# A change to a kernel

A Trainium2 kernel in raw Bass. Each change is traced through the code before it is run; then its result is given, and at the end why.

## The inputs

From the reference program:

~~~python
D_MODEL = 1024
BATCH = 1
SEQ = 1024
DEPTH = 1
CHUNK = 64
N_Q_HEADS = 8
N_KV_HEADS = 2
GQA_GROUP = N_Q_HEADS // N_KV_HEADS
HEAD_DIM = 64
ATT_WIDTH = N_Q_HEADS * HEAD_DIM
ATT_KV_WIDTH = N_KV_HEADS * HEAD_DIM
WINDOW = 128
BAND_CHUNKS = WINDOW // CHUNK
ROPE_THETA = 10000.0
DN_HEADS = 4
DN_HEAD_DIM = 128
DN_WIDTH = DN_HEADS * DN_HEAD_DIM
DN_QKV = 3 * DN_WIDTH
CONV_K = 4
D_FF = 4 * D_MODEL
N_BRANCHES = 2
IN_SPLITS = (ATT_WIDTH, ATT_KV_WIDTH, ATT_KV_WIDTH, DN_QKV, DN_HEADS, DN_HEADS, DN_WIDTH, N_BRANCHES * D_MODEL)
IN_COLS = int(sum(IN_SPLITS))
SPLIT_POINTS = tuple(int(v) for v in np.cumsum(IN_SPLITS)[:-1])
DEEPNORM_ALPHA = (2 * DEPTH) ** 0.25
DEEPNORM_BETA = (8 * DEPTH) ** -0.25
LN_EPS = 1e-5
RMS_EPS = 1e-6
kernel_name = "hybrid_swa_sink_gated_deltanet_deepnorm"
_drawn_inputs = setup_inputs
def setup_inputs(seed: int = 0) -> dict:
    key = jax.random.key(seed)
    ks = jax.random.split(key, 16)
    L = DEPTH
    nrm = jax.random.normal
    x = nrm(ks[0], (BATCH, SEQ, D_MODEL), jnp.float32)
    w_in = nrm(ks[1], (L, D_MODEL, IN_COLS), jnp.float32) * D_MODEL ** -0.5
    attn_sink = nrm(ks[2], (L, N_Q_HEADS), jnp.float32) * 0.5
    conv_w = nrm(ks[3], (L, CONV_K, DN_QKV), jnp.float32) * CONV_K ** -0.5
    a_log = jnp.log(jax.random.uniform(ks[4], (L, DN_HEADS), jnp.float32, minval=1.0, maxval=16.0))
    dt = jnp.exp(jax.random.uniform(ks[5], (L, DN_HEADS), jnp.float32, minval=math.log(1e-3), maxval=math.log(1e-1)))
    dt_bias = dt + jnp.log(-jnp.expm1(-dt))
    dn_norm_w = 1.0 + 0.1 * nrm(ks[6], (L, DN_HEAD_DIM), jnp.float32)
    w_branch_attn = nrm(ks[7], (L, ATT_WIDTH, D_MODEL), jnp.float32) * ATT_WIDTH ** -0.5
    w_branch_dn = nrm(ks[8], (L, DN_WIDTH, D_MODEL), jnp.float32) * DN_WIDTH ** -0.5
    w_out = nrm(ks[9], (L, D_MODEL, D_MODEL), jnp.float32) * (D_MODEL ** -0.5) * DEEPNORM_BETA
    ln1_g = 1.0 + 0.1 * nrm(ks[10], (L, D_MODEL), jnp.float32)
    ln1_b = 0.02 * nrm(ks[11], (L, D_MODEL), jnp.float32)
    w_up = nrm(ks[12], (L, D_MODEL, D_FF), jnp.float32) * D_MODEL ** -0.5
    w_down = nrm(ks[13], (L, D_FF, D_MODEL), jnp.float32) * (D_FF ** -0.5) * DEEPNORM_BETA
    ln2_g = 1.0 + 0.1 * nrm(ks[14], (L, D_MODEL), jnp.float32)
    ln2_b = 0.02 * nrm(ks[15], (L, D_MODEL), jnp.float32)
    return {'x': x, 'w_in': w_in, 'attn_sink': attn_sink, 'conv_w': conv_w, 'a_log': a_log, 'dt_bias': dt_bias, 'dn_norm_w': dn_norm_w, 'w_branch_attn': w_branch_attn, 'w_branch_dn': w_branch_dn, 'w_out': w_out, 'ln1_g': ln1_g, 'ln1_b': ln1_b, 'w_up': w_up, 'w_down': w_down, 'ln2_g': ln2_g, 'ln2_b': ln2_b}
def setup_inputs(seed=0):
    import zlib
    import numpy as np
    out = dict(_drawn_inputs(seed))
    spreads = {}
    factors = {'attn_sink': 8.0, 'a_log': 3.564, 'dn_norm_w': 3.307, 'ln1_b': 2.714, 'ln2_b': 2.878}
    for name, (base, spread) in spreads.items():
        noise = np.random.default_rng([zlib.crc32(name.encode()), seed]).standard_normal(out[name].shape)
        drawn = base * np.exp(spread * noise) if base else spread * noise
        out[name] = __import__('jax').numpy.asarray(drawn.astype(out[name].dtype))
    for name, factor in factors.items():
        out[name] = (out[name] * factor).astype(out[name].dtype)
    return out
~~~

## The kernel

This version passes the check below. Parts that the changes do not touch are left out, as marked.

~~~python
from contextlib import ExitStack
import numpy as np
import concourse.bass as bass
from concourse import mybir
F32 = mybir.dt.float32
F32R = mybir.dt.float32r
I32 = mybir.dt.int32
ALU = mybir.AluOpType
ACT = mybir.ActivationFunctionType
AX = mybir.AxisListType.X
P = 128
D = 1024
S = 1024
KT = D // P
NT = S // P
HALF = S // 2
CH = 64
HD = 64
NH = 4
FF = 4 * D
N_DN, N_DZ, N_Q, N_K, N_GATE = 12, 4, 4, 1, 16
B_Q = N_DN
B_K = B_Q + N_Q
B_DZ = B_K + N_K
B_GATE = B_DZ + N_DZ
N_PARK = B_GATE + N_GATE
B_BR = N_PARK
B_OUT = B_BR + KT
B_FFN = B_OUT + KT
NG = FF // (4 * P)
N_BLOCKS = B_FFN + 8 * NG
PAD = CH
AVW = P + 2 * NH
ALPHA = 2.0 ** 0.25
LN_EPS, RMS_EPS = 1e-5, 1e-6
QSCALE = float(P) ** -0.5
SSCALE = float(HD) ** -0.5
BIG = 1e30
MAGIC = float(0x5F3759DF)
G_RAW, G_CUM, G_BETA, G_NBEG, G_EG, G_EGL, G_SDE, G_SDO, G_MASK = 0, 4, 8, 12, 16, 20, 24, 28, 32
NV = 36
C_ID, C_UB, C_MU, C_ML, C_LV, C_ONE = 0, 1, 2, 3, 4, 10
NC = 11
KB = 1024
SLOT_KB = [160, 168, 64, 72, 184, 176, 80, 88]
RING2_KB = [176, 184]
def constants():
# ... lines 48 to 68 left out
def hybrid_block(nc, A, out):
    with ExitStack() as ctx:
        base = 16512
        def at(name, kb, shape, dt=F32, extra=0):
            return nc.alloc_sbuf_tensor_at(name, shape, dt, offset=base + kb * KB + extra)
        def sem(name):
            return ctx.enter_context(nc.semaphore(name))
        park = nc.dram_tensor("park", [N_PARK, P, PAD + S], F32, kind="Internal").ap()
        vpark = nc.dram_tensor("vpark", [PAD + S, P], F32, kind="Internal").ap()
        xh = at("xh", 0, [P, KT, S], F32R)
# ... lines 79 to 141 left out
        acc = at("acc", 0, [P, NT, 2, D])
        hff = at("hff", 0, [P, NT, 2, 2, HALF], F32R)
        x1 = at("x1", 96, [P, NT, 2, KT, P], F32R)
        lngb = at("lngb", 152, [P, 2, D])
        xres = [at(f"xres{t}", 96 + 8 * t, [P, D])[:, :] for t in range(NT - 1)] + [at("xres7", 200, [P, D], extra=512)[:, :]]
        ln2gb = at("ln2gb", 96, [P, 2, D])
        fin = [at(f"fin{i}", 104, [P, D], extra=4096 * i) for i in range(NT)]
        ring2h = [at(f"ring2h{s}", RING2_KB[s], [P, KT, P], F32R) for s in range(2)]
        ring2l = [at(f"ring2l{s}", RING2_KB[s] + 4, [P, KT, P], F32R) for s in range(2)]
        slh = [at(f"slh{s}", SLOT_KB[s], [P, KT, P], F32R) for s in range(8)]
        sll = [at(f"sll{s}", SLOT_KB[s] + 4, [P, KT, P], F32R) for s in range(8)]
        raw = [at(f"raw{s}", 192 + 4 * s, [P, KT * P]) for s in range(2)]
        cst = at("cst", 200, [P, NC, P])
        G = at("G", 200, [P, NT, NV], extra=5632)
# ... lines 156 to 180 left out
        bst = at("bst", 200, [P, NT, 2, 6], extra=4608)
        bmv = at("bmv", 200, [P, NT, 2], extra=4992)
        lva, lrs, lnt, nmr = [at(name, 200, [P, NT], extra=5056 + 32 * i) for i, name in enumerate(("lva", "lrs", "lnt", "nmr"))]
        relu = [at(f"relu{i}", 200, [P, HALF], extra=512 + 2048 * i) for i in range(2)]
        ps = [ctx.enter_context(nc.psum_tensor(f"ps{i}", [P, 512], F32)) for i in range(8)]
# ... lines 186 to 193 left out
        w_raw_in = [sem(f"w_raw_in{i}") for i in range(2)]
        w_hi = sem("w_hi")
        w_ready = sem("w_ready")
        uni_mm = sem("uni_mm")
        uni_out = sem("uni_out")
        x_in = [sem(f"x_in{i}") for i in range(NT)]
# ... lines 200 to 287 left out
        out_used = sem("out_used")
        oz_mm = sem("oz_mm")
        z_ok = sem("z_ok")
        xr_in = [sem(f"xr_in{i}") for i in range(8)]
        gb_in = sem("gb_in")
        zz_ok = sem("zz_ok")
        x1_ok = sem("x1_ok")
        x1t_mm = sem("x1t_mm")
        x1h_ok = sem("x1h_ok")
        x1l_ok = sem("x1l_ok")
        up_mm = sem("up_mm")
        rl_ok = sem("rl_ok")
        hf_ok = sem("hf_ok")
        hh_ok = sem("hh_ok")
        hl_ok = sem("hl_ok")
        dn_mm = sem("dn_mm")
        acc_ok = sem("acc_ok")
        fin_pool = sem("fin_pool")
        fin_dve = sem("fin_dve")
        fin_g = sem("fin_g")
        st_ok = sem("st_ok")
        nrm_ok = sem("nrm_ok")
        g_ok = sem("g_ok")
        w_hi_act = sem("w_hi_act")
        gb2_in = sem("gb2_in")
        res_out = sem("res_out")
# ... lines 314 to 317 left out
        def _(sp):
# ... lines 319 to 412 left out
            for t in range(NT):
# ... lines 414 to 416 left out
                sp.dma_start(xres[t], A["x"][t * P:(t + 1) * P, :]).then_inc(xr_in[t], 16)
            load_w(B_FFN, B_FFN % 2)
            load_w(B_FFN + 1, (B_FFN + 1) % 2)
            for n in range(B_FFN + 2, B_FFN + 8):
                load_w(n, n % 2)
            with sp.Fori(1, NG) as g:
                for j in range(8):
                    load_w(8 * g + (B_FFN + j), (B_FFN + j) % 2)
            sp.wait_ge(up_mm, 8 * NG - 4)
            sp.dma_start(ln2gb[:, :, :], A["ln2"]).then_inc(gb2_in, 16)
            def store(t):
                sp.dma_start(out[t * P:(t + 1) * P, :], fin[t][:, :]).then_inc(res_out, 16)
            for t in range(6):
                if t < 4:
                    sp.wait_ge(fin_pool, t + 1)
                else:
                    sp.wait_ge(fin_dve, t - 3)
                store(t)
            t = NT - 1
            for n in range(2):
                sp.wait_ge(fin_dve, n + 3)
                sp.dma_start(out[t * P:(t + 1) * P, n * 512:(n + 1) * 512], fin[t][:, n * 512:(n + 1) * 512]).then_inc(res_out, 16)
            sp.wait_ge(fin_pool, 5)
            store(6)
# ... lines 441 to 447 left out
        def _(pool):
            def split(m, rawslot, hi, lo, n=None):
# ... lines 450 to 455 left out
                pool.tensor_tensor(lo[:, :, :], src, hi[:, :, :].bitcast(F32), ALU.subtract).then_inc(w_ready, 1)
            def split_lo(rawslot, hi, lo, u):
                src = raw[rawslot][:, :].rearrange("p (k c) -> p k c", k=KT)
                pool.wait_ge(w_hi_act, u + 1)
                pool.tensor_tensor(lo[:, :, :], src, hi[:, :, :].bitcast(F32), ALU.subtract).then_inc(w_ready, 1)
# ... lines 461 to 519 left out
            for j in range(8):
                split_lo((B_FFN + j) % 2, slh[j], sll[j], j)
            with pool.Fori(1, NG) as g:
                for j in range(4):
                    pool.wait_ge(up_mm, 8 * g + (j - 3))
                    split(4 * g + (B_FFN + j) // 2, (B_FFN + j) % 2, slh[j], sll[j], 4 * g + (B_FFN - 4 + j))
                for j in range(4, 8):
                    split_lo((B_FFN + j) % 2, slh[j], sll[j], 4 * g + j)
            pool.wait_ge(gb2_in, 16)
            for i, t in enumerate((0, 1, 2, 3, 6)):
                pool.wait_ge(nrm_ok, t + NT + 1)
                pool.tensor_tensor(fin[t][:, :], fin[t][:, :], ln2gb[:, 0, :], ALU.mult).then_inc(fin_g, 1)
                pool.wait_ge(fin_g, i + 1)
                pool.tensor_tensor(fin[t][:, :], fin[t][:, :], ln2gb[:, 1, :], ALU.add).then_inc(fin_pool, 1)
        @block.scalar
        def _(act):
# ... lines 536 to 728 left out
            def norm(t, dst, base):
                act.wait_ge(st_ok, base + t + 1)
                act.activation(dst, acc[:, t, 0, :], ACT.Identity, bias=nmr[:, t:t + 1], scale=lrs[:, t:t + 1]).then_inc(nrm_ok, 1)
            def x1_hi(t):
                for n in range(2):
                    act.wait_ge(x1t_mm, 2 * t + n + 1)
                    cp(x1[:, t, 0, 4 * n:4 * n + 4, :], hv(ps[4 + 2 * (t % 2) + n])).then_inc(x1h_ok, 1)
            def acc_start(t):
                act.wait_ge(x1_ok, t + 1)
                act.activation(acc[:, t, 0, :], acc[:, t, 1, :], ACT.Copy, scale=ALPHA).then_inc(zz_ok, 1)
            def w_hi_part(g, j):
                if isinstance(g, int) and g == 0:
                    if j < 7:
                        act.wait_ge(out_used, j + 1)
                    else:
                        act.wait_ge(oz_mm, 2 * NT)
                elif j == 4:
                    act.wait_ge(dn_mm, 16 * g)
                n = B_FFN + j
                act.wait_ge(w_raw_in[n % 2], 64 * g + 16 * (n // 2) + 16)
                cp(slh[j][:, :, :], raw[n % 2][:, :].rearrange("p (k c) -> p k c", k=KT)).then_inc(w_hi_act, 1)
            for t in range(4):
                norm(t, acc[:, t, 1, :], 0)
            norm(4, acc[:, 4, 1, :], 0)
            norm(5, acc[:, 5, 1, :], 0)
            x1_hi(0)
            acc_start(0)
            x1_hi(1)
            x1_hi(2)
            w_hi_part(0, 0)
            w_hi_part(0, 1)
            x1_hi(3)
            norm(6, acc[:, 6, 1, :], 0)
            w_hi_part(0, 2)
            w_hi_part(0, 3)
            x1_hi(4)
            norm(7, acc[:, 7, 1, :], 0)
            acc_start(1)
            acc_start(2)
            acc_start(3)
            def ffn_up(g, h, after=None):
                blocks = h == (0 if isinstance(g, int) else 1)
                if blocks:
                    w_hi_part(g, 4)
                    w_hi_part(g, 5)
                for f in range(4):
                    u = 8 * g + (4 * h + f)
                    act.wait_ge(up_mm, u + 1)
                    if not (isinstance(u, int) and u < 2):
                        act.wait_ge(hl_ok, u - 1)
                    act.activation(relu[f % 2][:, :], ps[f][:, :], ACT.Relu).then_inc(rl_ok, 1)
                    act.wait_ge(hf_ok, u + 1)
                    cp(hff[:, 4 * h + f, 1, 0, :], relu[f % 2][:, :]).then_inc(hh_ok, 1)
                    if after:
                        after(f)
                    if blocks and f in (1, 2):
                        w_hi_part(g, 5 + f)
            def rest_hi(f):
                for t in {1: (5, 6), 2: (7,)}.get(f, ()):
                    x1_hi(t)
            act.wait_ge(z_ok, 2 * NT)
            ffn_up(0, 0, rest_hi)
            for t in range(4, NT):
                acc_start(t)
            ffn_up(0, 1)
            with act.Fori(1, NG) as g:
                ffn_up(g, 0)
                ffn_up(g, 1)
            for t in range(NT):
                norm(t, fin[t][:, :], NT)
        @block.vector
        def _(dve):
# ... lines 801 to 1004 left out
            PER = 34
# ... lines 1006 to 1039 left out
            def combine(t):
                dve.wait_ge(xr_in[t], 16)
# ... lines 1042 to 1080 left out
            def ffn_up(g, h, after=None):
                for f in range(4):
                    u = 8 * g + (4 * h + f)
                    dve.wait_ge(rl_ok, u + 1)
                    r = relu[f % 2][:, :]
                    tt(r, r, r, ALU.mult).then_inc(hf_ok, 1)
                    dve.wait_ge(hh_ok, u + 1)
                    tt(hff[:, 4 * h + f, 1, 1, :], r, hff[:, 4 * h + f, 1, 0, :].bitcast(F32), ALU.subtract).then_inc(hl_ok, 1)
                    if after:
                        after(f)
            def add_down(g, h, i):
                t, n = 4 * h + i // 2, i % 2
                if isinstance(g, int) and g == 0 and n == 0:
                    dve.wait_ge(zz_ok, t + 1)
                dve.wait_ge(dn_mm, 16 * g + (8 * h + i + 1))
                a = acc[:, t, 0, n * 512:(n + 1) * 512]
                tt(a, a, ps[4 + i % 4][:, :], ALU.add).then_inc(acc_ok, 1)
            def ffn_down(g, h):
                for i in range(8):
                    add_down(g, h, i)
            def rest_lo(f):
                for t in {1: (5, 6), 2: (7,)}.get(f, ()):
                    x1_lo(t)
            ffn_up(0, 0, rest_lo)
            ffn_up(0, 1)
            ffn_down(0, 0)
            with dve.Fori(1, NG - 1) as g:
                ffn_up(g, 0)
                ffn_down(g - 1, 1)
                ffn_up(g, 1)
                ffn_down(g, 0)
            def stats2(t):
                dve.wait_ge(acc_ok, 16 * (NG - 1) + 2 * t + 2)
                stats(t)
            def scale2(t, cols):
                r = fin[t][:, cols]
                dve.wait_ge(nrm_ok, NT + t + 1)
                if t == 4:
                    dve.wait_ge(gb2_in, 16)
                chain(tt(r, r, ln2gb[:, 0, cols], ALU.mult))
                tt(r, r, ln2gb[:, 1, cols], ALU.add).then_inc(fin_dve, 1)
            ffn_up(NG - 1, 0)
            ffn_down(NG - 2, 1)
            ffn_up(NG - 1, 1)
            for t in range(4):
                add_down(NG - 1, 0, 2 * t)
                add_down(NG - 1, 0, 2 * t + 1)
                stats2(t)
            deviation(0, 4)
            for t in range(4, NT):
                add_down(NG - 1, 1, 2 * t - 8)
                if t == 6:
                    scale2(4, slice(0, D))
                add_down(NG - 1, 1, 2 * t - 7)
                stats2(t)
                if t < 6:
                    deviation(t, t + 1)
            deviation(6, 8)
            scale2(5, slice(0, D))
            scale2(7, slice(0, 512))
            scale2(7, slice(512, D))
        @block.tensor
        def _(pe):
# ... lines 1144 to 1460 left out
            def ffn_up(g, h, after=None):
                for f in range(4):
                    u = 8 * g + (4 * h + f)
                    if h == 0:
                        pe.wait_ge(w_ready, 8 * g + (B_FFN + f + 1))
                    if isinstance(g, int) and g == 0 and h == 0:
                        pe.wait_ge(z_ok, 14 if f < 2 else 16)
                        pe.wait_ge(x1l_ok, 8)
                    else:
                        pe.wait_ge(rl_ok, u - 3)
                    if h == 1 and isinstance(g, int) and g == 0:
                        pe.wait_ge(x1l_ok, 16)
                    for k in range(KT):
                        hs = slice(4 * h, 4 * h + 4)
                        last = three(ps[f][:, :].rearrange("p (t s) -> p t s", t=4), slh[f][:, k, :], sll[f][:, k, :],
                                     x1[:, hs, 0, k, :], x1[:, hs, 1, k, :], k == 0, k == KT - 1)
                    last.then_inc(up_mm, 1)
                    if after:
                        after(f)
            def ffn_down(g, h):
                for i in range(8):
                    t, n = i // 2, i % 2
                    ns = slice(n * 512, (n + 1) * 512)
                    if i == 0:
                        pe.wait_ge(hl_ok, 8 * g + (4 * h + 4))
                    if isinstance(g, int) and g == 0 and h == 0 and i < 4:
                        pe.wait_ge(x1l_ok, 16)
                    else:
                        pe.wait_ge(acc_ok, 16 * g + (8 * h + i - 3))
                    for f in range(4):
                        if h == 0 and i == 0:
                            pe.wait_ge(w_ready, 8 * g + (B_FFN + f + 5))
                        hh = hff[:, 4 * h + f, 1, 0, t * P:(t + 1) * P]
                        hl = hff[:, 4 * h + f, 1, 1, t * P:(t + 1) * P]
                        last = three(ps[4 + i % 4][:, :], hh, hl, wh[4 + f][:, ns], wl[4 + f][:, ns], f == 0, f == 3)
                    last.then_inc(dn_mm, 1)
            def rest_t(f):
                for t in {1: (5, 6), 2: (7,)}.get(f, ()):
                    x1_t(t)
            ffn_up(0, 0, rest_t)
            ffn_up(0, 1)
            ffn_down(0, 0)
            with pe.Fori(1, NG) as g:
                ffn_up(g, 0)
                ffn_down(g - 1, 1)
                ffn_up(g, 1)
                ffn_down(g, 0)
            ffn_down(NG - 1, 1)
_SPLITS = dict(aq=(0, 512), ak=(512, 640), av=(640, 768), dn=(768, 2304), beta=(2304, 2308), da=(2308, 2312), dz=(2312, 2824), gate=(2824, 4872))
def kernel(x, w_in, attn_sink, conv_w, a_log, dt_bias, dn_norm_w, w_branch_attn, w_branch_dn, w_out, ln1_g, ln1_b, w_up, w_down, ln2_g, ln2_b):
# ... lines 1511 to 1517 left out
    cols = np.concatenate([col["dn"], col["aq"][:, pair], col["ak"], col["dz"], col["gate"],
                           np.concatenate([f(w_branch_attn)[0][pair], f(w_branch_dn)[0]], 0)], 1)
    def col_blocks(m):
        return m.reshape(KT, P, -1, P).transpose(2, 1, 0, 3).reshape(-1, P, KT * P)
    up = col_blocks(f(w_up)[0])
    down = f(w_down)[0].reshape(FF // P, P, D)
    ffn = np.concatenate([np.concatenate([up[4 * g:4 * g + 4], down[4 * g:4 * g + 4]]) for g in range(NG)])
    wblk = np.concatenate([col_blocks(cols), f(w_out)[0].reshape(KT, P, D), ffn])
# ... lines 1526 to 1539 left out
    ins = {k: nc.dram_tensor("in_" + k, list(v.shape), mybir.dt.from_np(v.dtype), kind="ExternalInput").ap() for k, v in arrays.items()}
    out = nc.dram_tensor("out_x", [S, D], F32, kind="ExternalOutput").ap()
# ... lines 1542 to 1545 left out
~~~

## The check

Each version is built for the chip and then run in the instruction-level simulator with its race detector on. The run must end, and the outputs must be finite and agree with the reference within bounds. A version can fail by a data race, a semaphore race, a deadlock, NaN or inf, wrong values, a read of memory that it has not written, or a refusal by the build. The simulator fills memory that was never written with NaN and refuses most reads of bytes that still belong to an earlier tile.

## Change 1, to the kernel above

~~~diff
--- before.py
+++ after.py
@@ -28,7 +28,12 @@
 B_OUT = B_BR + KT
 B_FFN = B_OUT + KT
 NG = FF // (4 * P)
-N_BLOCKS = B_FFN + 8 * NG
+NF = FF // P
+NP = NF // 2
+Q_A11, Q_A12, Q_A22, Q_S1, Q_S2, Q_S3, Q_S4, Q_A21 = range(8)
+PASSES = [(Q_A11, "B11"), (Q_S1, "T1"), (Q_S3, "T3"), (Q_S2, "T2"), (Q_A12, "B21"), (Q_S4, "B22"), (Q_A22, "T4")]
+RAW_OF_PASS = ["B11", "B12", "B22", None, "B21", None, None]
+NSR, NTR = 5, 4
 PAD = CH
 AVW = P + 2 * NH
 ALPHA = 2.0 ** 0.25
@@ -44,6 +49,8 @@
 KB = 1024
 SLOT_KB = [160, 168, 64, 72, 184, 176, 80, 88]
 RING2_KB = [176, 184]
+B11_KB = [192, 194, 196, 198] + [64 + 2 * i for i in range(12)]
+Z_KB = [160 + 4 * t for t in range(8)]
 def constants():
     i = np.arange(P)
     same = (i[:, None] // CH) == (i[None, :] // CH)
@@ -75,6 +82,8 @@
             return ctx.enter_context(nc.semaphore(name))
         park = nc.dram_tensor("park", [N_PARK, P, PAD + S], F32, kind="Internal").ap()
         vpark = nc.dram_tensor("vpark", [PAD + S, P], F32, kind="Internal").ap()
+        xpark = nc.dram_tensor("xpark", [NT, P, D], F32, kind="Internal").ap()
+        hpark = nc.dram_tensor("hpark", [NP, P, 7, HALF], F32, kind="Internal").ap()
         xh = at("xh", 0, [P, KT, S], F32R)
         xl = at("xl", 32, [P, KT, S], F32R)
         xraw = at("xraw", 64, [P, KT, S])
@@ -140,12 +149,24 @@
         gtb = [at(f"gtb{q}", 84, [P, S], extra=8192 * q) for q in range(2)]
         mg = at("mg", 0, [P, NT, 2, KT, P], F32R)
         acc = at("acc", 0, [P, NT, 2, D])
-        hff = at("hff", 0, [P, NT, 2, 2, HALF], F32R)
+        hq = [at(f"hq{e}", 16 * e, [P, 8, HALF]) for e in range(2)]
         x1 = at("x1", 96, [P, NT, 2, KT, P], F32R)
         lngb = at("lngb", 152, [P, 2, D])
         xres = [at(f"xres{t}", 96 + 8 * t, [P, D])[:, :] for t in range(NT - 1)] + [at("xres7", 200, [P, D], extra=512)[:, :]]
+        wraw = [at(f"wraw{s_}", SLOT_KB[s_] + 4, [P, KT, P]) for s_ in range(8)]
+        S_KB = [32, 36, 40, 44, 88]
+        sraw = [at(f"sraw{s_}", kb, [P, HALF]) for s_, kb in enumerate(S_KB)]
+        slow = [at(f"slow{s_}", kb, [P, HALF], F32R) for s_, kb in enumerate(S_KB)]
+        shi = [at(f"shi{s_}", kb, [P, HALF], F32R, extra=2048) for s_, kb in enumerate(S_KB)]
+        traw = [at(f"traw{s_}", 48 + 4 * s_, [P, HALF]) for s_ in range(NTR)]
+        tlow = [at(f"tlow{s_}", 48 + 4 * s_, [P, HALF], F32R) for s_ in range(NTR)]
+        thi = [at(f"thi{s_}", 48 + 4 * s_, [P, HALF], F32R, extra=2048) for s_ in range(NTR)]
+        down = {"B11": [at(f"b11_{i}", kb, [P, HALF]) for i, kb in enumerate(B11_KB)],
+                "B12": [at(f"b12_{i}", 2 * i, [P, HALF]) for i in range(NP)],
+                "B22": [at(f"b22_{i}", 96 + 2 * i, [P, HALF]) for i in range(NP)],
+                "B21": [at(f"b21_{i}", 128 + 2 * i, [P, HALF]) for i in range(NP)]}
+        zt = [at(f"zt{t}", kb, [P, D]) for t, kb in enumerate(Z_KB)]
         ln2gb = at("ln2gb", 96, [P, 2, D])
-        fin = [at(f"fin{i}", 104, [P, D], extra=4096 * i) for i in range(NT)]
         ring2h = [at(f"ring2h{s}", RING2_KB[s], [P, KT, P], F32R) for s in range(2)]
         ring2l = [at(f"ring2l{s}", RING2_KB[s] + 4, [P, KT, P], F32R) for s in range(2)]
         slh = [at(f"slh{s}", SLOT_KB[s], [P, KT, P], F32R) for s in range(8)]
@@ -181,7 +202,6 @@
         bst = at("bst", 200, [P, NT, 2, 6], extra=4608)
         bmv = at("bmv", 200, [P, NT, 2], extra=4992)
         lva, lrs, lnt, nmr = [at(name, 200, [P, NT], extra=5056 + 32 * i) for i, name in enumerate(("lva", "lrs", "lnt", "nmr"))]
-        relu = [at(f"relu{i}", 200, [P, HALF], extra=512 + 2048 * i) for i in range(2)]
         ps = [ctx.enter_context(nc.psum_tensor(f"ps{i}", [P, 512], F32)) for i in range(8)]
         A0, A1, T0, C0, C1, O0 = ps[2:8]
         hv = lambda bank: bank[:, :].rearrange("p (h d) -> p h d", h=NH)
@@ -288,27 +308,34 @@
         out_used = sem("out_used")
         oz_mm = sem("oz_mm")
         z_ok = sem("z_ok")
-        xr_in = [sem(f"xr_in{i}") for i in range(8)]
         gb_in = sem("gb_in")
-        zz_ok = sem("zz_ok")
         x1_ok = sem("x1_ok")
         x1t_mm = sem("x1t_mm")
         x1h_ok = sem("x1h_ok")
         x1l_ok = sem("x1l_ok")
+        up_in = [sem(f"up_in{i}") for i in range(8)]
+        up_hi = sem("up_hi")
+        up_w = sem("up_w")
         up_mm = sem("up_mm")
         rl_ok = sem("rl_ok")
-        hf_ok = sem("hf_ok")
-        hh_ok = sem("hh_ok")
-        hl_ok = sem("hl_ok")
-        dn_mm = sem("dn_mm")
-        acc_ok = sem("acc_ok")
-        fin_pool = sem("fin_pool")
-        fin_dve = sem("fin_dve")
-        fin_g = sem("fin_g")
+        hsq_ok = sem("hsq_ok")
+        hs_ok = sem("hs_ok")
+        xp_out = sem("xp_out")
+        h_out = [sem(f"h_out{i}") for i in range(2)]
+        dn_ld = [sem(f"dn_ld{i}") for i in range(NSR)]
+        zx_in = sem("zx_in")
+        sh_ok = sem("sh_ok")
+        th_ok = sem("th_ok")
+        ta_ok = sem("ta_ok")
+        sl_ok = sem("sl_ok")
+        tl_ok = sem("tl_ok")
+        dstep = sem("dstep")
+        dtile = sem("dtile")
+        fl_ok = sem("fl_ok")
+        ln2_ok = sem("ln2_ok")
         st_ok = sem("st_ok")
         nrm_ok = sem("nrm_ok")
         g_ok = sem("g_ok")
-        w_hi_act = sem("w_hi_act")
         gb2_in = sem("gb2_in")
         res_out = sem("res_out")
         cb0_ok = sem("cb0_ok")
@@ -414,30 +441,73 @@
                 if t == NT - 1:
                     sp.wait_ge(mg_l, 2 * KT)
                     sp.dma_start(lngb[:, :, :], A["ln1"]).then_inc(gb_in, 16)
-                sp.dma_start(xres[t], A["x"][t * P:(t + 1) * P, :]).then_inc(xr_in[t], 16)
-            load_w(B_FFN, B_FFN % 2)
-            load_w(B_FFN + 1, (B_FFN + 1) % 2)
-            for n in range(B_FFN + 2, B_FFN + 8):
-                load_w(n, n % 2)
-            with sp.Fori(1, NG) as g:
-                for j in range(8):
-                    load_w(8 * g + (B_FFN + j), (B_FFN + j) % 2)
-            sp.wait_ge(up_mm, 8 * NG - 4)
-            sp.dma_start(ln2gb[:, :, :], A["ln2"]).then_inc(gb2_in, 16)
-            def store(t):
-                sp.dma_start(out[t * P:(t + 1) * P, :], fin[t][:, :]).then_inc(res_out, 16)
+                sp.dma_start(xres[t], A["x"][t * P:(t + 1) * P, :]).then_inc(x_in[t], 16)
+            def store_x1(t):
+                sp.wait_ge(x1_ok, t + 1)
+                sp.dma_start(xpark[t, :, :], acc[:, t, 1, :]).then_inc(xp_out, 16)
+            def load_up(n):
+                j = n % 8
+                if n < 7:
+                    sp.wait_ge(out_used, n + 1)
+                elif n == 7:
+                    sp.wait_ge(oz_mm, 2 * NT)
+                else:
+                    sp.wait_ge(up_mm, 4 * ((n - 8) // 2) + 3 + n % 2)
+                blk = B_FFN + 8 * (n // 4) + n % 4
+                sp.dma_start(wraw[j][:, :, :].rearrange("p k c -> p (k c)"), A["wblk"][blk, :, :]).then_inc(up_in[j], 16)
+            def store_h(q):
+                e = q % 2
+                sp.wait_ge(hsq_ok, 4 * q + 4)
+                sp.dma_start(hpark[q, :, 0:3, :], hq[e][:, 0:3, :]).then_inc(h_out[e], 16)
+                sp.wait_ge(hs_ok, q + 1)
+                sp.dma_start(hpark[q, :, 3:7, :], hq[e][:, 3:7, :]).then_inc(h_out[e], 16)
             for t in range(6):
-                if t < 4:
-                    sp.wait_ge(fin_pool, t + 1)
-                else:
-                    sp.wait_ge(fin_dve, t - 3)
-                store(t)
+                store_x1(t)
+            for n in range(4):
+                load_up(n)
+            store_x1(6)
+            for n in range(4, 8):
+                load_up(n)
+            store_x1(7)
+            for q in range(NP):
+                for n in (2 * q + 8, 2 * q + 9):
+                    if n < NF:
+                        load_up(n)
+                store_h(q)
+            def down_block(kind, i):
+                f, half = 2 * i + (kind[1] == "2"), int(kind[2]) - 1
+                return A["wblk"][B_FFN + 8 * (f // 4) + 4 + f % 4, :, half * HALF:(half + 1) * HALF]
+            def load_step(n):
+                j, i = divmod(n, NP)
+                kind, s = RAW_OF_PASS[j], n % NSR
+                if n == 4:
+                    sp.wait_ge(up_mm, 4 * NP)
+                if n >= NSR:
+                    sp.wait_ge(dstep, n - NSR + 1)
+                if n < NP:
+                    sp.wait_ge(h_out[i % 2], 32 * (i // 2 + 1))
+                if n == NP:
+                    sp.wait_ge(h_out[0], 16 * NP)
+                    sp.wait_ge(h_out[1], 16 * NP)
+                sp.dma_start(sraw[s][:, :], hpark[i, :, PASSES[j][0], :]).then_inc(dn_ld[s], 16)
+                if kind is not None:
+                    sp.dma_start(down[kind][i][:, :], down_block(kind, i)).then_inc(dn_ld[s], 16)
+            for n in range(7 * NP):
+                load_step(n)
+                if n == NP - 3:
+                    sp.wait_ge(xp_out, 16 * NT)
+                    for t in range(NT):
+                        sp.dma_start(zt[t][:, :], xpark[t, :, :]).then_inc(zx_in, 16)
+                if n == 6 * NP + NSR:
+                    sp.wait_ge(dstep, 6 * NP)
+                    sp.dma_start(ln2gb[:, :, :], A["ln2"]).then_inc(gb2_in, 16)
+            for t in range(NT - 1):
+                sp.wait_ge(ln2_ok, 2 * t + 2)
+                sp.dma_start(out[t * P:(t + 1) * P, :], zt[t][:, :]).then_inc(res_out, 16)
             t = NT - 1
             for n in range(2):
-                sp.wait_ge(fin_dve, n + 3)
-                sp.dma_start(out[t * P:(t + 1) * P, n * 512:(n + 1) * 512], fin[t][:, n * 512:(n + 1) * 512]).then_inc(res_out, 16)
-            sp.wait_ge(fin_pool, 5)
-            store(6)
+                sp.wait_ge(ln2_ok, 2 * t + n + 1)
+                sp.dma_start(out[t * P:(t + 1) * P, n * 512:(n + 1) * 512], zt[t][:, n * 512:(n + 1) * 512]).then_inc(res_out, 16)
             sp.wait_ge(res_out, 16 * (NT + 1))
             for q in range(2):
                 sp.wait_ge(dn_out[q], 8 * N_DN)
@@ -453,10 +523,6 @@
                 src = raw[rawslot][:, :].rearrange("p (k c) -> p k c", k=KT)
                 pool.tensor_copy(hi[:, :, :], src).then_inc(w_hi, 1)
                 pool.wait_ge(w_hi, n + 1)
-                pool.tensor_tensor(lo[:, :, :], src, hi[:, :, :].bitcast(F32), ALU.subtract).then_inc(w_ready, 1)
-            def split_lo(rawslot, hi, lo, u):
-                src = raw[rawslot][:, :].rearrange("p (k c) -> p k c", k=KT)
-                pool.wait_ge(w_hi_act, u + 1)
                 pool.tensor_tensor(lo[:, :, :], src, hi[:, :, :].bitcast(F32), ALU.subtract).then_inc(w_ready, 1)
             split(0, 0, ring2h[0], ring2l[0])
             split(0, 1, ring2h[1], ring2l[1])
@@ -517,20 +583,6 @@
             for t in range(4):
                 pool.wait_ge(g_ok, t + 1)
                 pool.tensor_tensor(acc[:, t, 1, :], acc[:, t, 1, :], lngb[:, 1, :], ALU.add).then_inc(x1_ok, 1)
-            for j in range(8):
-                split_lo((B_FFN + j) % 2, slh[j], sll[j], j)
-            with pool.Fori(1, NG) as g:
-                for j in range(4):
-                    pool.wait_ge(up_mm, 8 * g + (j - 3))
-                    split(4 * g + (B_FFN + j) // 2, (B_FFN + j) % 2, slh[j], sll[j], 4 * g + (B_FFN - 4 + j))
-                for j in range(4, 8):
-                    split_lo((B_FFN + j) % 2, slh[j], sll[j], 4 * g + j)
-            pool.wait_ge(gb2_in, 16)
-            for i, t in enumerate((0, 1, 2, 3, 6)):
-                pool.wait_ge(nrm_ok, t + NT + 1)
-                pool.tensor_tensor(fin[t][:, :], fin[t][:, :], ln2gb[:, 0, :], ALU.mult).then_inc(fin_g, 1)
-                pool.wait_ge(fin_g, i + 1)
-                pool.tensor_tensor(fin[t][:, :], fin[t][:, :], ln2gb[:, 1, :], ALU.add).then_inc(fin_pool, 1)
         @block.scalar
         def _(act):
             cp = lambda o_, i_: act.activation(o_, i_, ACT.Copy)
@@ -726,76 +778,65 @@
                 for h in range(2):
                     act.wait_ge(mg_a, 2 * c + h + 1)
                     cp(mg[:, 4 * h:4 * h + 4, 0, c, :], gta[q][:, h * HALF:(h + 1) * HALF].rearrange("p (t s) -> p t s", t=4)).then_inc(mg_h, 1)
-            def norm(t, dst, base):
-                act.wait_ge(st_ok, base + t + 1)
-                act.activation(dst, acc[:, t, 0, :], ACT.Identity, bias=nmr[:, t:t + 1], scale=lrs[:, t:t + 1]).then_inc(nrm_ok, 1)
+            def norm(t):
+                act.wait_ge(st_ok, t + 1)
+                act.activation(acc[:, t, 1, :], acc[:, t, 0, :], ACT.Identity, bias=nmr[:, t:t + 1], scale=lrs[:, t:t + 1]).then_inc(nrm_ok, 1)
             def x1_hi(t):
                 for n in range(2):
                     act.wait_ge(x1t_mm, 2 * t + n + 1)
                     cp(x1[:, t, 0, 4 * n:4 * n + 4, :], hv(ps[4 + 2 * (t % 2) + n])).then_inc(x1h_ok, 1)
-            def acc_start(t):
-                act.wait_ge(x1_ok, t + 1)
-                act.activation(acc[:, t, 0, :], acc[:, t, 1, :], ACT.Copy, scale=ALPHA).then_inc(zz_ok, 1)
-            def w_hi_part(g, j):
-                if isinstance(g, int) and g == 0:
-                    if j < 7:
-                        act.wait_ge(out_used, j + 1)
-                    else:
-                        act.wait_ge(oz_mm, 2 * NT)
-                elif j == 4:
-                    act.wait_ge(dn_mm, 16 * g)
-                n = B_FFN + j
-                act.wait_ge(w_raw_in[n % 2], 64 * g + 16 * (n // 2) + 16)
-                cp(slh[j][:, :, :], raw[n % 2][:, :].rearrange("p (k c) -> p k c", k=KT)).then_inc(w_hi_act, 1)
+            def up_split(n):
+                act.wait_ge(up_in[n % 8], 16 * (n // 8) + 16)
+                cp(slh[n % 8][:, :, :], wraw[n % 8][:, :, :]).then_inc(up_hi, 1)
             for t in range(4):
-                norm(t, acc[:, t, 1, :], 0)
-            norm(4, acc[:, 4, 1, :], 0)
-            norm(5, acc[:, 5, 1, :], 0)
+                norm(t)
+            norm(4)
+            norm(5)
             x1_hi(0)
-            acc_start(0)
             x1_hi(1)
             x1_hi(2)
-            w_hi_part(0, 0)
-            w_hi_part(0, 1)
+            up_split(0)
+            up_split(1)
             x1_hi(3)
-            norm(6, acc[:, 6, 1, :], 0)
-            w_hi_part(0, 2)
-            w_hi_part(0, 3)
+            norm(6)
+            up_split(2)
+            up_split(3)
             x1_hi(4)
-            norm(7, acc[:, 7, 1, :], 0)
-            acc_start(1)
-            acc_start(2)
-            acc_start(3)
-            def ffn_up(g, h, after=None):
-                blocks = h == (0 if isinstance(g, int) else 1)
-                if blocks:
-                    w_hi_part(g, 4)
-                    w_hi_part(g, 5)
-                for f in range(4):
-                    u = 8 * g + (4 * h + f)
-                    act.wait_ge(up_mm, u + 1)
-                    if not (isinstance(u, int) and u < 2):
-                        act.wait_ge(hl_ok, u - 1)
-                    act.activation(relu[f % 2][:, :], ps[f][:, :], ACT.Relu).then_inc(rl_ok, 1)
-                    act.wait_ge(hf_ok, u + 1)
-                    cp(hff[:, 4 * h + f, 1, 0, :], relu[f % 2][:, :]).then_inc(hh_ok, 1)
-                    if after:
-                        after(f)
-                    if blocks and f in (1, 2):
-                        w_hi_part(g, 5 + f)
-            def rest_hi(f):
-                for t in {1: (5, 6), 2: (7,)}.get(f, ()):
-                    x1_hi(t)
-            act.wait_ge(z_ok, 2 * NT)
-            ffn_up(0, 0, rest_hi)
-            for t in range(4, NT):
-                acc_start(t)
-            ffn_up(0, 1)
-            with act.Fori(1, NG) as g:
-                ffn_up(g, 0)
-                ffn_up(g, 1)
-            for t in range(NT):
-                norm(t, fin[t][:, :], NT)
+            norm(7)
+            def up_relu(q, j):
+                u = 4 * q + j
+                act.wait_ge(up_mm, u + 1)
+                if j == 0 and q >= 2:
+                    act.wait_ge(h_out[q % 2], 32 * (q // 2))
+                act.activation(hq[q % 2][:, (Q_A11, Q_A12, Q_A21, Q_A22)[j], :], ps[j][:, :], ACT.Relu).then_inc(rl_ok, 1)
+            for q in range(NP):
+                for j in range(4):
+                    if q == 0 and j == 0:
+                        act.wait_ge(xp_out, 16 * 4)
+                    up_relu(q, j)
+                    if q == 0 and j < 3:
+                        for t in ((5, 6), (7,), ())[j]:
+                            x1_hi(t)
+                    if j >= 2:
+                        n = 2 * q + 2 + j
+                        if n < NF:
+                            up_split(n)
+            def down_hi(n):
+                j, i = divmod(n, NP)
+                s, m = n % NSR, n % NTR
+                loads = sum(2 if RAW_OF_PASS[k // NP] else 1 for k in range(s, n + 1, NSR))
+                act.wait_ge(dn_ld[s], 16 * loads)
+                cp(shi[s][:, :], sraw[s][:, :]).then_inc(sh_ok, 1)
+                kind = PASSES[j][1]
+                if n >= NTR:
+                    act.wait_ge(dstep, n - NTR + 1)
+                if kind[0] == "T":
+                    act.wait_ge(ta_ok, sum(PASSES[k // NP][1][0] == "T" for k in range(n + 1)))
+                src = traw[m] if kind in ("T1", "T4") else down[{"T3": "B12", "T2": "B12"}.get(kind, kind)][i]
+                cp(thi[m][:, :], src[:, :]).then_inc(th_ok, 1)
+            act.wait_ge(up_mm, 4 * NP)
+            for n in range(7 * NP):
+                down_hi(n)
         @block.vector
         def _(dve):
             done = {"n": 0, "base": 0}
@@ -1038,7 +1079,7 @@
                 dve.scalar_tensor_tensor(out=nmr[:, a:b], in0=bmv[:, a:b, 0], scalar=-1.0, in1=lrs[:, a:b],
                                          op0=ALU.mult, op1=ALU.mult).then_inc(st_ok, b - a)
             def combine(t):
-                dve.wait_ge(xr_in[t], 16)
+                dve.wait_ge(x_in[t], 32)
                 for n in range(2):
                     dve.wait_ge(oz_mm, 2 * t + n + 1)
                     bank = 2 * t + n if t < 4 else 2 * (t % 2) + n
@@ -1078,67 +1119,130 @@
                     x1_lo({5: 0, 6: 3, 7: 4}[t])
                 scale1(t)
                 offset1(t)
-            def ffn_up(g, h, after=None):
-                for f in range(4):
-                    u = 8 * g + (4 * h + f)
-                    dve.wait_ge(rl_ok, u + 1)
-                    r = relu[f % 2][:, :]
-                    tt(r, r, r, ALU.mult).then_inc(hf_ok, 1)
-                    dve.wait_ge(hh_ok, u + 1)
-                    tt(hff[:, 4 * h + f, 1, 1, :], r, hff[:, 4 * h + f, 1, 0, :].bitcast(F32), ALU.subtract).then_inc(hl_ok, 1)
-                    if after:
-                        after(f)
-            def add_down(g, h, i):
-                t, n = 4 * h + i // 2, i % 2
-                if isinstance(g, int) and g == 0 and n == 0:
-                    dve.wait_ge(zz_ok, t + 1)
-                dve.wait_ge(dn_mm, 16 * g + (8 * h + i + 1))
-                a = acc[:, t, 0, n * 512:(n + 1) * 512]
-                tt(a, a, ps[4 + i % 4][:, :], ALU.add).then_inc(acc_ok, 1)
-            def ffn_down(g, h):
-                for i in range(8):
-                    add_down(g, h, i)
-            def rest_lo(f):
-                for t in {1: (5, 6), 2: (7,)}.get(f, ()):
-                    x1_lo(t)
-            ffn_up(0, 0, rest_lo)
-            ffn_up(0, 1)
-            ffn_down(0, 0)
-            with dve.Fori(1, NG - 1) as g:
-                ffn_up(g, 0)
-                ffn_down(g - 1, 1)
-                ffn_up(g, 1)
-                ffn_down(g, 0)
-            def stats2(t):
-                dve.wait_ge(acc_ok, 16 * (NG - 1) + 2 * t + 2)
-                stats(t)
-            def scale2(t, cols):
-                r = fin[t][:, cols]
-                dve.wait_ge(nrm_ok, NT + t + 1)
-                if t == 4:
-                    dve.wait_ge(gb2_in, 16)
-                chain(tt(r, r, ln2gb[:, 0, cols], ALU.mult))
-                tt(r, r, ln2gb[:, 1, cols], ALU.add).then_inc(fin_dve, 1)
-            ffn_up(NG - 1, 0)
-            ffn_down(NG - 2, 1)
-            ffn_up(NG - 1, 1)
-            for t in range(4):
-                add_down(NG - 1, 0, 2 * t)
-                add_down(NG - 1, 0, 2 * t + 1)
-                stats2(t)
-            deviation(0, 4)
+            def up_lo(n):
+                dve.wait_ge(up_hi, n + 1)
+                tt(sll[n % 8][:, :, :], wraw[n % 8][:, :, :], slh[n % 8][:, :, :].bitcast(F32), ALU.subtract).then_inc(up_w, 1)
+            def up_square(q, j):
+                r = hq[q % 2][:, (Q_A11, Q_A12, Q_A21, Q_A22)[j], :]
+                dve.wait_ge(rl_ok, 4 * q + j + 1)
+                tt(r, r, r, ALU.mult).then_inc(hsq_ok, 1)
+            def up_sums(q):
+                h = lambda k: hq[q % 2][:, k, :]
+                dve.wait_ge(hsq_ok, 4 * q + 4)
+                chain(tt(h(Q_S1), h(Q_A21), h(Q_A22), ALU.subtract))
+                tt(h(Q_S3), h(Q_A11), h(Q_A21), ALU.subtract)
+                chain(tt(h(Q_S2), h(Q_S1), h(Q_A11), ALU.subtract))
+                tt(h(Q_S4), h(Q_S2), h(Q_A12), ALU.add).then_inc(hs_ok, 1)
+            for n in range(4):
+                up_lo(n)
+            for q in range(NP):
+                for j in range(4):
+                    up_square(q, j)
+                    if q == 0 and j < 3:
+                        for t in ((5, 6), (7,), ())[j]:
+                            x1_lo(t)
+                    if j >= 2:
+                        n = 2 * q + 2 + j
+                        if n < NF:
+                            up_lo(n)
+                up_sums(q)
+            def t_add(n):
+                j, i = divmod(n, NP)
+                kind, m = PASSES[j][1], n % NTR
+                b = lambda k: down[k][i][:, :]
+                if n >= NTR and kind in ("T1", "T4"):
+                    dve.wait_ge(dstep, n - NTR + 1)
+                if kind == "T1":
+                    s = n % NSR
+                    dve.wait_ge(dn_ld[s], 16 * sum(2 if RAW_OF_PASS[k // NP] else 1 for k in range(s, n + 1, NSR)))
+                    tt(traw[m][:, :], b("B11"), b("B12"), ALU.add).then_inc(ta_ok, 1)
+                elif kind == "T3":
+                    s = n % NSR
+                    dve.wait_ge(dn_ld[s], 16 * sum(2 if RAW_OF_PASS[k // NP] else 1 for k in range(s, n + 1, NSR)))
+                    tt(b("B12"), b("B12"), b("B22"), ALU.add).then_inc(ta_ok, 1)
+                elif kind == "T2":
+                    tt(b("B12"), b("B12"), b("B11"), ALU.add).then_inc(ta_ok, 1)
+                elif kind == "T4":
+                    tt(traw[m][:, :], b("B12"), b("B21"), ALU.add).then_inc(ta_ok, 1)
+            def down_lo(n):
+                j, i = divmod(n, NP)
+                s, m = n % NSR, n % NTR
+                kind = PASSES[j][1]
+                dve.wait_ge(sh_ok, n + 1)
+                tt(slow[s][:, :], sraw[s][:, :], shi[s][:, :].bitcast(F32), ALU.subtract).then_inc(sl_ok, 1)
+                src = traw[m] if kind in ("T1", "T4") else down[{"T3": "B12", "T2": "B12"}.get(kind, kind)][i]
+                dve.wait_ge(th_ok, n + 1)
+                tt(tlow[m][:, :], src[:, :], thi[m][:, :].bitcast(F32), ALU.subtract).then_inc(tl_ok, 1)
+            quad = lambda t, k: zt[t + 4 * (k > 2)][:, (0, HALF)[k % 2 == 0]:][:, 0:HALF]
+            Z11, Z12, Z21, Z22 = 1, 2, 3, 4
+            TERMS = [((Z11, ALU.add), (Z12, ALU.subtract), (Z21, ALU.add), (Z22, ALU.subtract)),
+                     ((Z12, ALU.add), (Z22, ALU.add)),
+                     ((Z21, ALU.add), (Z22, ALU.subtract)),
+                     ((Z12, ALU.subtract), (Z21, ALU.add), (Z22, ALU.subtract)),
+                     ((Z11, ALU.add),), ((Z12, ALU.add),), ((Z21, ALU.add),)]
+            def flush(j, t, k):
+                quadrant, op = TERMS[j][k]
+                z = quad(t, quadrant)
+                bank = ps[4 * (j % 2) + t][:, :]
+                if t == 0 and k == 0:
+                    if j < 6:
+                        dve.wait_ge(dstep, NP * (j + 1))
+                    if j == 0:
+                        dve.wait_ge(zx_in, 16 * NT)
+                    else:
+                        dve.wait_ge(fl_ok, 4 * sum(len(x) for x in TERMS[:j]))
+                if j == 6:
+                    dve.wait_ge(dtile, t + 1)
+                if j == 0:
+                    dve.scalar_tensor_tensor(out=z, in0=z, scalar=ALPHA, in1=bank, op0=ALU.mult, op1=op).then_inc(fl_ok, 1)
+                else:
+                    tt(z, z, bank, op).then_inc(fl_ok, 1)
+            N_FLUSH = 4 * sum(len(x) for x in TERMS)
+            def half_stats(t, n):
+                dve.bn_stats(bst[:, t, n, :], zt[t][:, n * HALF:(n + 1) * HALF])
+            def deviation2(a, b):
+                for t in range(a, b):
+                    ins = dve.bn_aggr(bmv[:, t, :], bst[:, t, :, :].rearrange("p a b -> p (a b)"))
+                chain(ins)
+                chain(dve.tensor_scalar(lva[:, a:b], bmv[:, a:b, 1], LN_EPS, None, ALU.add))
+                newton(lva[:, a:b], lrs[:, a:b], lnt[:, a:b])
+            def finish(t, parts=((0, D),)):
+                for a, b in parts:
+                    z = zt[t][:, a:b]
+                    chain(dve.scalar_tensor_tensor(out=z, in0=z, scalar=bmv[:, t, 0:1], in1=ln2gb[:, 0, a:b], op0=ALU.subtract, op1=ALU.mult))
+                    dve.scalar_tensor_tensor(out=z, in0=z, scalar=lrs[:, t:t + 1], in1=ln2gb[:, 1, a:b], op0=ALU.mult, op1=ALU.add).then_inc(ln2_ok, 2 // len(parts))
+            n_steps = 7 * NP
+            todo = []
+            for n in range(n_steps):
+                j, i = divmod(n, NP)
+                if n == 0:
+                    t_add(0)
+                if n + 1 < n_steps:
+                    t_add(n + 1)
+                down_lo(n)
+                if j:
+                    terms = len(TERMS[j - 1])
+                    if i < 4 * terms:
+                        flush(j - 1, i // terms, i % terms)
+                if j == 6:
+                    if i == 4:
+                        dve.wait_ge(fl_ok, N_FLUSH - 4)
+                        for t in range(4):
+                            half_stats(t, 0)
+                            half_stats(t, 1)
+                    if i == 6:
+                        for t in range(4, NT):
+                            half_stats(t, 1)
+                        deviation2(0, 4)
+                        dve.wait_ge(gb2_in, 16)
+                    if 8 <= i < 12:
+                        finish(i - 8)
             for t in range(4, NT):
-                add_down(NG - 1, 1, 2 * t - 8)
-                if t == 6:
-                    scale2(4, slice(0, D))
-                add_down(NG - 1, 1, 2 * t - 7)
-                stats2(t)
-                if t < 6:
-                    deviation(t, t + 1)
-            deviation(6, 8)
-            scale2(5, slice(0, D))
-            scale2(7, slice(0, 512))
-            scale2(7, slice(512, D))
+                flush(6, t - 4, 0)
+                dve.wait_ge(fl_ok, N_FLUSH - 7 + t)
+                chain(dve.bn_stats(bst[:, t, 0, :], zt[t][:, 0:HALF]))
+                deviation2(t, t + 1)
+                finish(t, ((0, D),) if t < NT - 1 else ((0, HALF), (HALF, D)))
         @block.tensor
         def _(pe):
             mm = pe.matmul
@@ -1458,54 +1562,53 @@
             x1_t(2)
             out_tile(7, lambda: x1_t(3))
             x1_t(4)
-            def ffn_up(g, h, after=None):
-                for f in range(4):
-                    u = 8 * g + (4 * h + f)
-                    if h == 0:
-                        pe.wait_ge(w_ready, 8 * g + (B_FFN + f + 1))
-                    if isinstance(g, int) and g == 0 and h == 0:
-                        pe.wait_ge(z_ok, 14 if f < 2 else 16)
-                        pe.wait_ge(x1l_ok, 8)
-                    else:
-                        pe.wait_ge(rl_ok, u - 3)
-                    if h == 1 and isinstance(g, int) and g == 0:
+            def up(q, j):
+                h, f = j // 2, 2 * q + j % 2
+                if h == 0:
+                    pe.wait_ge(up_w, f + 1)
+                if q == 0:
+                    pe.wait_ge(z_ok, 14 if j < 2 else 16)
+                    pe.wait_ge(x1l_ok, 8 if h == 0 else 16)
+                else:
+                    pe.wait_ge(rl_ok, 4 * q + j - 3)
+                hs = slice(4 * h, 4 * h + 4)
+                for k in range(KT):
+                    last = three(ps[j][:, :].rearrange("p (t s) -> p t s", t=4), slh[f % 8][:, k, :], sll[f % 8][:, k, :],
+                                 x1[:, hs, 0, k, :], x1[:, hs, 1, k, :], k == 0, k == KT - 1)
+                last.then_inc(up_mm, 1)
+            for q in range(NP):
+                for j in range(4):
+                    up(q, j)
+                    if q == 0 and j < 3:
+                        for t in ((5, 6), (7,), ())[j]:
+                            x1_t(t)
+            def product(n, t, first, final):
+                bank = ps[4 * (n // NP % 2) + t]
+                s, m = n % NSR, n % NTR
+                ts = slice(t * P, (t + 1) * P)
+                return three(bank[:, :], shi[s][:, ts], slow[s][:, ts], thi[m][:, :], tlow[m][:, :], first, final)
+            n_fl = [0, 16, 24, 32, 44, 48, 52]
+            def operands(n):
+                pe.wait_ge(sl_ok, n + 1)
+                pe.wait_ge(tl_ok, n + 1)
+            for n in range(7 * NP - NTR):
+                j, i = divmod(n, NP)
+                operands(n)
+                if i == 0:
+                    if j == 0:
+                        pe.wait_ge(rl_ok, 4 * NP)
                         pe.wait_ge(x1l_ok, 16)
-                    for k in range(KT):
-                        hs = slice(4 * h, 4 * h + 4)
-                        last = three(ps[f][:, :].rearrange("p (t s) -> p t s", t=4), slh[f][:, k, :], sll[f][:, k, :],
-                                     x1[:, hs, 0, k, :], x1[:, hs, 1, k, :], k == 0, k == KT - 1)
-                    last.then_inc(up_mm, 1)
-                    if after:
-                        after(f)
-            def ffn_down(g, h):
-                for i in range(8):
-                    t, n = i // 2, i % 2
-                    ns = slice(n * 512, (n + 1) * 512)
-                    if i == 0:
-                        pe.wait_ge(hl_ok, 8 * g + (4 * h + 4))
-                    if isinstance(g, int) and g == 0 and h == 0 and i < 4:
-                        pe.wait_ge(x1l_ok, 16)
-                    else:
-                        pe.wait_ge(acc_ok, 16 * g + (8 * h + i - 3))
-                    for f in range(4):
-                        if h == 0 and i == 0:
-                            pe.wait_ge(w_ready, 8 * g + (B_FFN + f + 5))
-                        hh = hff[:, 4 * h + f, 1, 0, t * P:(t + 1) * P]
-                        hl = hff[:, 4 * h + f, 1, 1, t * P:(t + 1) * P]
-                        last = three(ps[4 + i % 4][:, :], hh, hl, wh[4 + f][:, ns], wl[4 + f][:, ns], f == 0, f == 3)
-                    last.then_inc(dn_mm, 1)
-            def rest_t(f):
-                for t in {1: (5, 6), 2: (7,)}.get(f, ()):
-                    x1_t(t)
-            ffn_up(0, 0, rest_t)
-            ffn_up(0, 1)
-            ffn_down(0, 0)
-            with pe.Fori(1, NG) as g:
-                ffn_up(g, 0)
-                ffn_down(g - 1, 1)
-                ffn_up(g, 1)
-                ffn_down(g, 0)
-            ffn_down(NG - 1, 1)
+                    elif j >= 2:
+                        pe.wait_ge(fl_ok, n_fl[j - 1])
+                for t in range(4):
+                    last = product(n, t, i == 0, i == NP - 1)
+                last.then_inc(dstep, 1)
+            for n in range(7 * NP - NTR, 7 * NP):
+                operands(n)
+            for t in range(4):
+                for n in range(7 * NP - NTR, 7 * NP):
+                    last = product(n, t, False, n == 7 * NP - 1)
+                last.then_inc(dtile, 1)
 _SPLITS = dict(aq=(0, 512), ak=(512, 640), av=(640, 768), dn=(768, 2304), beta=(2304, 2308), da=(2308, 2312), dz=(2312, 2824), gate=(2824, 4872))
 def kernel(x, w_in, attn_sink, conv_w, a_log, dt_bias, dn_norm_w, w_branch_attn, w_branch_dn, w_out, ln1_g, ln1_b, w_up, w_down, ln2_g, ln2_b):
     import concourse.bacc as bacc
~~~

### Trace

1. The hunks, in order.
 - Constants: pass tables, `NSR, NTR = 5, 4`, `B11_KB`, `Z_KB`.
 - DRAM: `xpark`, `hpark`.
 - SBUF: `hff`, `fin` and `relu` go. `hq`, `wraw`, `sraw/slow/shi`, `traw/tlow/thi`, `down` and `zt` come.
 - Semaphores: `xr_in`, `zz_ok`, `hf_ok`, `hh_ok`, `hl_ok`, `dn_mm`, `acc_ok`, the `fin_*` set and `w_hi_act` go. `up_in`, `xp_out`, `h_out`, `dn_ld`, `zx_in`, `dstep`, `dtile`, `fl_ok`, `ln2_ok` and others come.
 - SP: x1 stores, up loads, h stores, 112 step loads, z reloads, output stores.
 - Pool: the FFN splits and the final affine go.
 - ACT: `up_split`, `up_relu`, `down_hi`.
 - DVE: `up_lo`, squares, sums, `t_add`, `down_lo`, `flush`, LN2.
 - PE: `up`, `product`, with a tile-wise tail.

2. Algebra. Let P1..P7 be A11·B11, (A21−A22)(B11+B12), (A11−A21)(B12+B22), (A21−A22−A11)(B11+B12+B22), A12·B21, S4·B22 and A22·T4, where S4 = S2+A12 and T4 is the sum of all four B.
 - Z11 = P1+P5.
 - Z12 = −P1+P2−P4+P6 reduces to A11B12+A12B22.
 - Z21 = P1+P3+P4+P7 reduces to A21B11+A22B21.
 - Z22 = −P1+P2−P3−P4 reduces to A21B12+A22B22.
 `TERMS` matches, and P1 visits every quadrant once, so `ALPHA` scales each once.

3. Addresses in KB above base: B12 0–32, S 32–48 and 88–92, T 48–64, B11 192–200 and 64–88, B22 96–128, B21 128–160, Z 160–192. They are disjoint. `ln2gb` 96–104 covers B22[0..3], last used at n=83; its load waits `dstep` 96. `zt` 160–192 covers weight slots; SP waited `up_mm` 64 at n=4. B12 covers `hq`; n=16 waits both `h_out` totals of 256. These overlays are ordered.

4. Up weights. `load_up(8)` waits `up_mm` 3, after slot 0's second use (q=0, j=2). `load_up(9)` waits 4, and `load_up(31)` waits 4·11+4=48. ACT splits n=4,5 during q=0, before q=2 needs `up_w` 5. First trips: SP needs `x1_ok` 6 before load 0. ACT runs `norm(5)` before `up_split(0)`, and DVE needs only `x1_hi(0)` before `scale1(5)`. `norm(6)` follows `up_split(1)`, while `store_x1(6)` stands behind load 3. There is no cycle.

5. `hq` reuse. `up_relu(q,0)` waits `h_out[q%2]` at 32·(q//2): q=2 gives 32, q=14 gives 224. The next stores on that semaphore need this q's squares, so no later increment can help meet it. S3 has no increment of its own but precedes S4 on DVE, a strict FIFO, and S2's chain lies between them. A21 sits at index 7 and is not stored.

6. Down ring. `load_step(5)` waits `dstep` 1 and `load_step(111)` waits 107. ACT waits 108 at n=111. PE emits 112−4=108 `dstep` increments, so the tail cannot starve. Each `dn_ld[s]` wait takes the full count of everything issued on that slot. T2 writes B12 in place after DVE's earlier `th_ok` wait, so ACT has finished reading it.

7. PSUM. Passes alternate banks 0–3 and 4–7. Pass 2 waits `fl_ok` 16, pass 3 waits 24, pass 4 32, pass 5 44, pass 6 48; these equal 4 times the running term counts. Flush of pass 0 waits `dstep` 16. At the end `dtile` t+1 opens bank t while PE writes bank t+1, so no bank is shared.

8. LN2. `N_FLUSH` is 56. At j=6, i=4 the wait is 52, all earlier flushes. Final waits are 53..56. Between the early `bn_stats` and its `bn_aggr` at i=6 stand `ta_ok` (t_add at i=5) and ACT's `th_ok`. `ln2_ok` reaches 2 per tile, with 15 and 16 for the last halves, as SP expects. `STT` has one PSUM input, which is legal on DVE.

9. The x1 stores. The lines are `sp.dma_start(xpark[t, :, :], acc[:, t, 1, :]).then_inc(xp_out, 16)`, all eight on one semaphore, and ACT's `act.wait_ge(xp_out, 16 * 4)` before it writes `hq[0]` over `acc[0..1]`. Does 64 mean stores 0–3 finished? Stores 4 and 5 are issued in the same loop once `x1_ok` reaches 5 and 6, with no completion wait between, and 6 and 7 may follow. By the DMA page of the Trainium skill, completion is not FIFO per issuing engine, and DMAs sharing one semaphore can fill each other's count. Six to eight DMAs can supply the 64.

10. Does another chain order stores 0–3 before ACT's wait? `up_mm` 1 needs weights, `x1l_ok` and `z_ok`. The up loads wait `out_used` and `oz_mm`. None waits for a store's completion. Nothing closes it.

11. The same stores later. Store 4 reads `acc[:,4,1,:]` at 36–40 KB, and `load_step(1)` writes `sraw[1]` at 36 KB. Store 6 reads 52–56 KB, and ACT writes `thi[1]` at 54 KB. The full wait `sp.wait_ge(xp_out, 16 * NT)` comes only after `load_step(13)`. The `h_out` waits concern other DMAs. So these overwrites are also unordered, unless one queue's DMAs are taken as ordered, which the skill denies.

12. Weighing. Arithmetic, ring counts, banks and overlays hold. The first fault met is the partial wait of 64 on `xp_out`, which increments of later stores can meet; the 36 KB and 54 KB overwrites come afterwards. In practice the stores likely finish early, so values would be right and only a race detector would object. The forecast is a semaphore race at `xp_out`. What remains uncertain is whether the detector treats one queue's DMAs as ordered.

Verdict before the run: it fails with a semaphore race (chance of passing: 37 in 100).

### Result

The version passed the check. It also gave the right result on a Trainium2 chip.

## Why change 1 passed

A near version deadlocked:

~~~text
DeadlockException: Deadlock detected!
simulate(): machine quiescent with 7 timeline(s) still parked — deadlock:
  Core 0: DVE waits for SP, SP waits for PE, PE waits for DVE.
  The program has branches, so an instruction said to be still to come may never run.
  Core 0: DVE is stuck at I-5354 (EventSemaphore, just before kernel.py:1166): gb2_in (Sem248) is 0 and must be >= 16. SP I-1026 (DMACopy, kernel.py:503) would add 16, but comes 5 instructions after I-1017, where SP is stuck.
[cut]
~~~

From that version to this one:

~~~diff
--- before.py
+++ after.py
@@ -499,7 +499,7 @@
                     for t in range(NT):
                         sp.dma_start(zt[t][:, :], xpark[t, :, :]).then_inc(zx_in, 16)
-            sp.wait_ge(dstep, 5 * NP)
-            sp.wait_ge(tl_ok, 6 * NP)
-            sp.dma_start(ln2gb[:, :, :], A["ln2"]).then_inc(gb2_in, 16)
+                if n == 6 * NP + NSR:
+                    sp.wait_ge(dstep, 6 * NP)
+                    sp.dma_start(ln2gb[:, :, :], A["ln2"]).then_inc(gb2_in, 16)
             for t in range(NT - 1):
                 sp.wait_ge(ln2_ok, 2 * t + 2)
~~~

The easiest break is the cycle of the `ln2gb` load, the `dstep` ring and DVE's late wait. DVE runs `dve.wait_ge(gb2_in, 16)` at j=6, i=6, which is n=102, after `down_lo(102)`. Until it passes, `sl_ok` stays at 103. PE's `operands(103)` needs 104, so `dstep` stops at 103. `load_step(107)` needs 103 and passes; `load_step(108)` needs 104.

In the near version the load stood after the whole step loop, behind that wait. This ties to the message: `gb2_in` is 0, SP's adding DMA lies ahead of where SP is stuck, and DVE, SP and PE form a ring. That SP is parked at step 108 is likely, from this count; the message does not name the semaphore.

Here `if n == 6 * NP + NSR:` issues the load after step 101. That step already waited for `dstep` 97, which PE reaches once `down_lo(96)` is done, well before n=102. Safety holds too: `ln2gb` covers the first four `B22` tiles, last used at steps 80 to 83, and `sp.wait_ge(dstep, 6 * NP)` asks for 96.

The deciding rule, from the code and the message: SP runs in order, so a load that DVE awaits must precede any SP wait needing DVE's later work.

The trace in hindsight. Step 9 was true: 64 on `xp_out` alone does not prove stores 0 to 3 finished. Steps 10 to 12 went wrong. Step 10 was right that no up load waits for a store's completion, but its conclusion "Nothing closes it" was false. The DMA page says an increment is a strongly ordered write, landing after every earlier write from that SDMA engine, and that 128 partitions use all 16 engines. `load_up(0)` is issued after stores 0 to 5, and `up_split(0)` takes its full `up_in[0]` before ACT's first `up_relu`. So stores 0 and 1, whose `acc` tiles `hq[0]` covers, have landed, even if `xp_out` 64 proves nothing alone. Later up loads close stores 6 and 7 the same way, refuting step 11. The checker accepted the partial wait.

Step 3 tested only whether the `ln2gb` load was late enough. Neither step 6 nor step 8 asked whether it came early enough for DVE's `gb2_in` wait at n=102; counting `dstep` to 103 would have shown that risk and its closure.

To carry over. When a load reuses ring-era memory, check both ends: late enough for the last reader, and issued before the first wait on its queue that needs the load's own consumer to advance past its wait for that load. Before calling a partial DMA count a race, check whether a full-count wait ahead of it, on a later DMA of the same queue using all 16 engines, already covers the earlier writes.
